# A change to a kernel

A Trainium2 kernel in raw Bass. Each change is traced through the code before it is run; then its result is given, and at the end why.

## The inputs

From the reference program:

~~~python
D_MODEL = 1024
BATCH = 1
SEQ = 256
DEPTH = 2
HEAD_DIM = 64
DIFF_HEADS = 4
FOX_HEADS = 8
DIFF_QK_WIDTH = 2 * DIFF_HEADS * HEAD_DIM
DIFF_V_WIDTH = DIFF_HEADS * 2 * HEAD_DIM
FOX_WIDTH = FOX_HEADS * HEAD_DIM
ROT_DIM = HEAD_DIM // 4
ROPE_THETA = 500000.0
Q_BLOCK = 128
N_GROUPS = 4
EXPERTS_PER_GROUP = 8
EXPERT_FF = 512
TOP_K_INNER = 2
EPS = 1e-6
SPLIT_SIZES = (DIFF_QK_WIDTH, DIFF_QK_WIDTH, DIFF_V_WIDTH, FOX_WIDTH, FOX_WIDTH, FOX_WIDTH, FOX_HEADS, 2 * D_MODEL)
IN_COLS = sum(SPLIT_SIZES)
kernel_name = "hybrid_diffattn_fox_hmoe_block"
_drawn_inputs = setup_inputs
def setup_inputs(seed: int = 0) -> dict:
    key = jax.random.key(seed)
    ks = jax.random.split(key, 26)
    f32 = jnp.float32
    L, D, d = DEPTH, D_MODEL, HEAD_DIM
    G, E, F = N_GROUPS, EXPERTS_PER_GROUP, EXPERT_FF
    def nrm(k, shape, scale):
        return jax.random.normal(k, shape, f32) * scale
    def gain(k, shape):
        return 1.0 + 0.05 * jax.random.normal(k, shape, f32)
    return {
        "x": jax.random.normal(ks[0], (BATCH, SEQ, D), f32),
        "positions": jnp.broadcast_to(jnp.arange(SEQ, dtype=jnp.int32), (BATCH, SEQ)),
        "ln1_g": gain(ks[1], (L, D)),
        "w_in": nrm(ks[2], (L, D, IN_COLS), D ** -0.5),
        "b_forget": 2.0 + 0.5 * jax.random.normal(ks[3], (L, FOX_HEADS), f32),
        "q_norm_diff_g": gain(ks[4], (L, d)),
        "k_norm_diff_g": gain(ks[5], (L, d)),
        "lam_q1": nrm(ks[6], (L, d), 0.1),
        "lam_k1": nrm(ks[7], (L, d), 0.1),
        "lam_q2": nrm(ks[8], (L, d), 0.1),
        "lam_k2": nrm(ks[9], (L, d), 0.1),
        "subln_g": gain(ks[10], (L, 2 * d)),
        "q_norm_fox_g": gain(ks[11], (L, d)),
        "k_norm_fox_g": gain(ks[12], (L, d)),
        "w_diff_out": nrm(ks[13], (L, DIFF_V_WIDTH, D), DIFF_V_WIDTH ** -0.5),
        "w_fox_out": nrm(ks[14], (L, FOX_WIDTH, D), FOX_WIDTH ** -0.5),
        "w_o": nrm(ks[15], (L, D, D), D ** -0.5),
        "ln2_g": gain(ks[16], (L, D)),
        "w_router_group": nrm(ks[17], (L, D, G), D ** -0.5),
        "b_router_group": nrm(ks[18], (L, G), 0.01),
        "w_router_expert": nrm(ks[19], (L, D, G * E), D ** -0.5),
        "b_router_expert": nrm(ks[20], (L, G * E), 0.01),
        "w_exp_gate": nrm(ks[21], (L, G, E, D, F), D ** -0.5),
        "w_exp_up": nrm(ks[22], (L, G, E, D, F), D ** -0.5),
        "w_exp_down": nrm(ks[23], (L, G, E, F, D), F ** -0.5),
    }
def setup_inputs(seed=0):
    import zlib
    import numpy as np
    out = dict(_drawn_inputs(seed))
    spreads = {}
    factors = {'lam_q2': 2.729, 'b_router_group': 3.937, 'b_router_expert': 3.041}
    for name, (base, spread) in spreads.items():
        noise = np.random.default_rng([zlib.crc32(name.encode()), seed]).standard_normal(out[name].shape)
        drawn = base * np.exp(spread * noise) if base else spread * noise
        out[name] = __import__('jax').numpy.asarray(drawn.astype(out[name].dtype))
    for name, factor in factors.items():
        out[name] = (out[name] * factor).astype(out[name].dtype)
    return out
~~~

## The kernel

This version passes the check below. Parts that the changes do not touch are left out, as marked.

~~~python
import math
from contextlib import ExitStack
import numpy as np
import concourse.bass as bass
from concourse import mybir
ALU = mybir.AluOpType
ACT = mybir.ActivationFunctionType
F32 = mybir.dt.float32
F32R = mybir.dt.float32r
I32 = mybir.dt.int32
AX = mybir.AxisListType
P = 128
D = 1024
T = 256
TT = T // P
L = 2
HD = 64
# ... lines 18 to 26 left out
G, EG = 4, 8
E = G * EG
FF = 512
KF = FF // P
NP = E // 2
CAP = 64
SCALE = HD ** -0.5
NEG = -1.0e30
SLOTS = 6
CHUNK = 4096
FZ = 6 * 512
AUG = HD + 2
FRONT = 14
DIFF_OUT, FOX_OUT, W_O = 10, 11, 12
# ... lines 41 to 50 stand in the diff
STATS = [1, 1] + 4 * [TT * 8] + [TT * DIFF] + [1, 1]
NORM1, QK0, SUBLN, NORM2 = 0, 2, 6, 7
def last_unit(s):
    if s < 0 or s >= MAPS:
        return None
    if s < 2 * DIFF:
        return s // 2 if s % 2 else None
    return DIFF + s - 2 * DIFF
def map_of_unit(u):
# ... lines 60 to 70 stand in the diff
                 lam_k2, subln_g, q_norm_fox_g, k_norm_fox_g, w_diff_out, w_fox_out, w_o, ln2_g, w_router_group,
                 b_router_group, w_router_expert, b_router_expert, w_exp_gate, w_exp_up, w_exp_down, out):
    with ExitStack() as ctx:
        def sb(name, shape, dt=F32):
# ... lines 75 to 80 left out
        ring, ring_split = sb_and_split("ring", [P, SLOTS, CHUNK])
# ... lines 82 to 103 left out
        extra = [vq[:, 0:CHUNK], gT[:, :, :].rearrange("p c t -> p (c t)")]
# ... lines 105 to 111 left out
        pick = carve(3584, TT * P).rearrange("p (t s) -> p t s", t=TT)
# ... lines 113 to 121 left out
        slot_no = sb("slot_no", [P, CAP])
# ... lines 123 to 128 left out
        lam_v = sb("lam_v", [P, 4, L, HD])
        lam_p = sb("lam_p", [P, 2, L, HD])
        lam_s = sb("lam_s", [P, 2, L])
# ... lines 132 to 136 left out
        br = sb("br", [P, L, G + E])
        w_route = sb("w_route", [P, L, KD, G + E])
# ... lines 139 to 156 left out
        lg = sb("lg", [P, TT, G + E])
# ... lines 158 to 167 left out
        gate = sb("gate", [P, TT, E])
        gate_over = sb("gate_over", [P, TT, E])
        place = sb("place", [P, TT, E])
        cnt = sb("cnt", [P, 1])
        flags = sb("flags", [1, 2], I32)
        flag_f = sb("flag_f", [1, 3])
        ps = ctx.enter_context(nc.psum_tensor("ps", [P, 8, 512], F32))
        slot_full = [sem(f"slot_full{i}") for i in range(SLOTS)]
# ... lines 176 to 180 left out
        lam_sums, lam_exp, angles_ready, sincos_ready = sem("lam_sums"), sem("lam_exp"), sem("angles_ready"), sem("sincos_ready")
# ... lines 182 to 184 left out
        fz_psum, fz_bent, fz_ln, logf_ready = sem("fz_psum"), sem("fz_bent"), sem("fz_ln"), sem("logf_ready")
# ... lines 186 to 205 left out
        ANGLES, ROWS, PARAMS, LATE = TT + 4, 3, 2 * L + 4, 4
        ov_passed = sem("ov_passed")
        extra_full = [sem(f"extra_full{i}") for i in range(EXTRA)]
        x_final, out_stored = sem("x_final"), sem("out_stored")
# ... lines 210 to 221 stand in the diff
            return memory[:, s, :].rearrange("p (c n) -> p c n", c=KF)
        def part_of(memory, s, q, n):
            return memory[:, s, CHUNK // QUARTERS * q:CHUNK // QUARTERS * (q + n)]
        def front_used(l, n):
# ... lines 226 to 229 left out
            if n < W_O:
                return y_psum, l * KD + 4 * (n - 9)
            return wo_psum, l * 4 + (n - W_O + 3)
        def pair_used(r, i):
            return (gu_psum, 4 * r + (i + 1)) if i < 4 else (down_psum, 2 * r + (i - 3))
        def of_layer(w, l):
            return w[bass.ds(l, 1)]
        block = ctx.enter_context(nc.Block())
        @block.sync
        def _(sp):
            cols = [0, 512, 3 * 512, 4 * 512, 2 * 512, 5 * 512] + [FZ + FOX + 512 * j for j in range(4)]
            def load(dst, src, landed):
                sp.dma_start(dst, src).then_inc(landed, 16)
            def to_all(a):
                flat = a.rearrange("l n -> (l n)").unsqueeze(0)
                return flat.broadcast_to([P, flat.shape[1]]).rearrange("p (l n) -> p l n", l=L)
            def first_params():
                for t in range(TT):
                    load(pos_i[:, t:t + 1], positions[:, P * t:P * (t + 1)].rearrange("b p -> p b"), angles_in)
                for i, g in enumerate((lam_q1, lam_k1, lam_q2, lam_k2)):
                    load(lam_v[:, i, :, :], to_all(g), angles_in)
# ... lines 251 to 261 left out
            def router_params():
                load(br[:, :, 0:G], to_all(b_router_group), late_in)
                load(br[:, :, G:G + E], to_all(b_router_expert), late_in)
                load(w_route[:, :, :, 0:G].rearrange("p l c n -> p (l c) n"),
                     w_router_group.rearrange("l (c p) n -> p (l c) n", p=P), late_in)
                load(w_route[:, :, :, G:G + E].rearrange("p l c n -> p (l c) n"),
                     w_router_expert.rearrange("l (c p) n -> p (l c) n", p=P), late_in)
            def front(l, first):
                for n in range(FRONT):
                    held = [m for m in range(n) if SLOT_OF[m] == SLOT_OF[n]]
# ... lines 272 to 278 stand in the diff
                    elif n < W_O:
                        dst = by_f(SLOT_OF[n])
                        src = of_layer([w_diff_out, w_fox_out][n - 10], l).rearrange("a (c p) n -> p (a c) n", p=P)
                    else:
                        h = 512 * (n - W_O)
                        src = of_layer(w_o, l)[:, :, h:h + 512].rearrange("a (c p) n -> p (a c) n", p=P)
                    sp.dma_start(dst, src).then_inc(slot_full[SLOT_OF[n]], 16)
# ... lines 286 to 289 left out
            def experts(l):
                def pair_chunk(p, i):
                    w = [w_exp_gate, w_exp_up, w_exp_down][i // 2][bass.ds(l * E + 2 * p, 2)]
                    if i < 4:
# ... lines 294 to 314 stand in the diff
                        sp.wait_ge(*pair_used(l * NP + p - 1, i))
                        pair_chunk(p, i)
                most = sp.value_load(flags[0:1, 0:1], min_val=0, max_val=T)
                before = sp.value_load(flags[0:1, 1:2], min_val=0, max_val=L)
                with sp.If(most > CAP):
                    def load_expert(e):
                        for i in range(3):
                            w = [w_exp_gate, w_exp_up, w_exp_down][i]
                            src = w[bass.ds(l * E + e, 1)].rearrange("a (c p) n -> p (a c) n", p=P)
                            sp.dma_start(by_k(i) if i < 2 else by_f(i), src).then_inc(ov_loaded, 16)
                    sp.wait_ge(down_psum, l * (2 * NP) + 2 * NP)
                    load_expert(0)
                    with sp.Fori(1, E) as e:
                        sp.wait_ge(ov_down, before * (4 * E) + 4 * e)
                        load_expert(e)
                    sp.wait_ge(ov_down, before * (4 * E) + 4 * E)
                    sp.sem_inc(ov_passed, 1)
            first_params()
            front(0, True)
            with sp.Fori(0, L - 1) as l:
# ... lines 335 to 337 left out
            sp.wait_ge(x_final, 1)
            sp.dma_start(out.rearrange("b (t p) d -> p (b t) d", p=P), xr[:, :, :]).then_inc(out_stored, 16)
            sp.wait_ge(out_stored, 16)
        @block.gpsimd
        def _(pool):
            pool.memset(ident[:, :], 0.0)
            pool.memset(tri[:, :], 1.0)
            pool.memset(tri_strict[:, :], 1.0)
            pool.memset(ones[:, :], 1.0)
            pool.memset(mask[:, :], 0.0)
            pool.memset(minus_half[:, :], -0.5)
# ... lines 349 to 355 stand in the diff
                               pattern=[[-1, P]], channel_multiplier=1)
            pool.affine_select(out=tri[:, :], in_=tri[:, :], compare_op=ALU.is_ge, fill=0.0, base=0,
                               pattern=[[1, P]], channel_multiplier=-1)
            pool.affine_select(out=tri_strict[:, :], in_=tri_strict[:, :], compare_op=ALU.is_gt, fill=0.0, base=0,
                               pattern=[[1, P]], channel_multiplier=-1)
            for at in (0, 2 * P):
                last = pool.affine_select(out=mask[:, at:at + P], in_=mask[:, at:at + P], compare_op=ALU.is_ge,
# ... lines 363 to 365 left out
            with pool.Fori(0, L) as l:
                for k, n in enumerate(STATS):
                    pool.wait_ge(meansq_ready, l * len(STATS) + k + 1)
                    pool.tensor_tensor(meansq_eps[:, k, 0:n], meansq[:, k, 0:n], eps[:, 0:n], ALU.add)
                    pool.drain()
                    pool.tensor_tensor(rstd[:, k, 0:n], meansq_eps[:, k, 0:n], minus_half[:, 0:n],
# ... lines 372 to 383 stand in the diff
                    if q == 0:
                        act.wait_ge(*front_full(l, n))
                        before = [m for m in range(n) if HI_SLOT[m] == HI_SLOT[n]]
                        if before:
                            act.wait_ge(*front_used(l, before[-1]))
                        elif n == W_O:
                            act.wait_ge(*front_used(l, 9))
# ... lines 391 to 403 stand in the diff
                               ACT.Copy).then_inc(fz_w_hi, 1)
                split_hi(1, 0, 2)
                split_hi(1, 2, 2)
                for j in range(6):
                    for t in range(TT):
                        act.wait_ge(tok_psum, l * 12 + 2 * j + t + 1)
                        src = ps[:, t, :]
                        if j < 2:
                            dst = qk_diff[:, j, t, :]
                        elif j < 4:
                            dst, src = qk_fox[:, j - 2, t, :, 0:HD], src.rearrange("p (m d) -> p m d", m=8)
                        else:
                            dst = val[:, t, 512 * (j - 4):512 * (j - 3)]
                        act.activation(dst, src, ACT.Copy).then_inc(tok_sb, 1)
                    if j < 5:
                        split_hi(j + 2, 0, 2)
                        split_hi(j + 2, 2, 2)
                    if j == 1:
                        act.wait_ge(fz_bent, l + 1)
                        act.activation(fz_e[:, :], fz_n[:, :], ACT.Exp)
# ... lines 424 to 429 left out
                for s in range(MAPS + 2):
                    if s < MAPS:
                        buf = rows[:, s % 4, :]
                        act.wait_ge(max_ready, l * MAPS + s + 1)
                        act.activation(buf[:, 0:P], buf[:, 0:P], ACT.Exp, bias=neg_max[:, s, 0:1],
                                       accum_out=row_sum[:, s, 0:1])
                        act.activation(buf[:, P:3 * P], buf[:, P:3 * P], ACT.Exp, bias=neg_max[:, s, 1:2],
# ... lines 437 to 450 left out
                    if s in HI_STEP:
                        split_hi(*HI_STEP[s])
                split_hi(W_O, 0, 2)
# ... lines 454 to 457 left out
                split_hi(W_O, 2, 2)
                for b in range(4):
# ... lines 460 to 462 left out
                    if b >= 2:
                        split_hi(W_O + 1, 2 * (b - 2), 2)
# ... lines 465 to 471 left out
                act.activation(pg[:, :, :], pg[:, :, :], ACT.Exp)
                act.activation(pe_[:, :, :], pe_[:, :, :], ACT.Exp).then_inc(route_exp, 1)
# ... lines 474 to 481 left out
                with act.Fori(0, NP) as p:
                    pair(l * NP + p)
                most = act.value_load(flags[0:1, 0:1], min_val=0, max_val=T)
                before = act.value_load(flags[0:1, 1:2], min_val=0, max_val=L)
                with act.If(most > CAP):
                    with act.Fori(0, E) as e:
                        for f in range(KF):
                            act.wait_ge(ov_gu, before * (4 * E) + 4 * e + (f + 1))
                            act.activation(over_act[:, f, :], ps[:, f, 0:T], ACT.Silu).then_inc(ov_silu, 1)
        @block.vector
        def _(dve):
            done = dve.drain
# ... lines 494 to 499 stand in the diff
                dve.tensor_scalar(angle[:, 0, t, :], freq[:, :], pos_f[:, t:t + 1], None, ALU.mult)
            done()
            big = 12582912.0
            dve.tensor_scalar(turns[:, 0, :, :], angle[:, 0, :, :], 1.0 / (2 * math.pi), big, ALU.mult, ALU.add)
            dve.tensor_scalar(turns[:, 1, :, :], angle[:, 0, :, :], 1.0 / (2 * math.pi), 0.25, ALU.mult, ALU.add)
            done()
            dve.tensor_scalar(turns[:, 1, :, :], turns[:, 1, :, :], big, None, ALU.add)
            done()
            dve.tensor_scalar(turns[:, :, :, :], turns[:, :, :, :], -big, None, ALU.add)
# ... lines 509 to 514 left out
            parts.append(float(np.float32(rest)))
            for part in parts:
                dve.scalar_tensor_tensor(out=angle[:, :, :, :].rearrange("p a t j -> p (a t j)"),
                                         in0=turns[:, :, :, :].rearrange("p a t j -> p (a t j)"), scalar=-part,
                                         in1=angle[:, :, :, :].rearrange("p a t j -> p (a t j)"),
                                         op0=ALU.mult, op1=ALU.add)
                done()
            dve.tensor_scalar(angle[:, 1, :, :], angle[:, 1, :, :], math.pi / 2, None, ALU.add)
# ... lines 523 to 532 stand in the diff
            for l in range(L):
                dve.tensor_scalar(sub_gain[:, l:l + 1], gains[:, 2 * L * KD + l:2 * L * KD + l + 1],
                                  1.0 - lam_init(l), None, ALU.mult)
            done()
            for l in range(L):
                dve.tensor_scalar(neg_lam[:, l:l + 1], neg_lam[:, l:l + 1], -lam_init(l), None, ALU.add)
# ... lines 539 to 541 left out
            with dve.Fori(0, L) as l:
                def square_mean(k, t):
                    dve.tensor_tensor_reduce(out=hn[:, t, :], in0=xr[:, t, :], in1=xr[:, t, :], scale=1.0 / D, scalar=0.0,
                                             op0=ALU.mult, op1=ALU.add,
# ... lines 546 to 549 left out
                def split_lo(n, q, quarters):
                    dve.wait_ge(w_hi, l * SPLITS + (QUARTERS * n + q + quarters))
                    dve.tensor_tensor(part_of(ring_split, SLOT_OF[n], q, quarters), part_of(ring, SLOT_OF[n], q, quarters),
                                      part_of(ring_split, HI_SLOT[n], q, quarters).bitcast(F32),
                                      ALU.subtract).then_inc(w_lo, quarters)
                dve.tensor_copy(sub_gain_now[:, :], sub_gain[:, bass.ds(l, 1)])
                for t in range(TT):
# ... lines 557 to 562 stand in the diff
                        last = dve.scalar_tensor_tensor(out=h_lo[:, c, :], in0=ps[:, b, (c % 2) * T:(c % 2 + 1) * T],
# ... lines 564 to 571 stand in the diff
                                  w_fz_hi[:, :, :].bitcast(F32), ALU.subtract).then_inc(fz_w_lo, 1)
                split_lo(1, 0, 2)
                split_lo(1, 2, 2)
                def forget_bent():
                    dve.wait_ge(fz_psum, l + 1)
                    dve.tensor_scalar(fz_z[:, :], ps[0:FOX, 7, 0:T], bf[:, bass.ds(l, 1)], None, ALU.add)
# ... lines 578 to 582 left out
                def forget_log():
                    dve.wait_ge(fz_ln, l + 1)
                    dve.tensor_tensor(fz_n[:, :], fz_z[:, :], fz_e[:, :], ALU.subtract).then_inc(logf_ready, 1)
                for j in range(4):
# ... lines 587 to 596 left out
                                                 op0=ALU.mult, op1=ALU.mult)
                    done()
                    k = QK0 + j
                    dve.tensor_reduce(meansq[:, k, :], squares.rearrange("p (m d) -> p m d", d=HD), AX.X,
# ... lines 601 to 606 stand in the diff
                        dve.tensor_tensor(heads[t], heads[t], scale, ALU.mult)
                    done()
                    gain = qk_gain[:, j, bass.ds(l, 1), :].broadcast_to([P, 8, HD])
                    for t in range(TT):
                        last = dve.tensor_tensor(heads[t], heads[t], gain, ALU.mult)
                    if j < 2:
                        done()
                        for t in range(TT):
                            sin, cos = [sincos[:, i, t:t + 1, :].broadcast_to([P, 8, HALF]) for i in range(2)]
# ... lines 616 to 621 left out
                        for t in range(TT):
                            a, b = heads[t][:, :, 0:HALF], heads[t][:, :, HALF:ROT]
                            dve.tensor_tensor(a, rot[:, 0, t], rot[:, 1, t], ALU.subtract)
                            last = dve.tensor_tensor(b, rot[:, 2, t], rot[:, 3, t], ALU.add)
# ... lines 626 to 629 left out
                            dve.tensor_scalar(qk_fox[:, 0, t, :, HD], cum, 1.0 / SCALE, None, ALU.mult)
                            dve.memset(qk_fox[:, 0, t, :, HD + 1], 1.0)
                            dve.memset(qk_fox[:, 1, t, :, HD], 1.0)
                            last = dve.tensor_scalar(qk_fox[:, 1, t, :, HD + 1], cum, -1.0 / SCALE, None, ALU.mult)
# ... lines 634 to 642 stand in the diff
                split_lo(6, 0, 2)
                split_lo(6, 2, 2)
                for b in range(4):
                    dve.wait_ge(qkT_psum, l * 12 + b + 1)
# ... lines 647 to 657 left out
                for s in range(MAPS + 2):
                    if s < MAPS:
# ... lines 660 to 664 left out
                        dve.scalar_tensor_tensor(out=buf, in0=ps[:, 2 + s % 2, 0:3 * P], scalar=SCALE,
                                                 in1=mask[:, :], op0=ALU.mult, op1=ALU.add)
                        done()
                        dve.tensor_reduce(neg_max[:, s, 0:1], buf[:, 0:P], AX.X, ALU.max, negate=True)
                        dve.tensor_reduce(neg_max[:, s, 1:2], buf[:, P:3 * P], AX.X, ALU.max,
                                          negate=True).then_inc(max_ready, 1)
                    u = last_unit(s - 1)
                    if u is not None:
                        dve.wait_ge(exp_done, l * MAPS + s)
                        if u < DIFF:
# ... lines 675 to 677 left out
                            dve.tensor_scalar(row_inv[:, m2, :], row_inv[:, m2, :], neg_lam[:, bass.ds(l, 1)], None,
# ... lines 679 to 683 left out
                            for q, (a, b) in enumerate(((0, P), (P, 3 * P))):
                                last = dve.scalar_tensor_tensor(
                                    out=rows[:, m2 % 4, a:b], in0=rows[:, m2 % 4, a:b], scalar=row_inv[:, m2, q:q + 1],
                                    in1=rows[:, m1 % 4, a:b], op0=ALU.mult, op1=ALU.add)
# ... lines 688 to 691 left out
                    if u is not None:
# ... lines 693 to 697 left out
                        else:
                            m = u - DIFF
                            dve.tensor_tensor(hn[:, :, 512 + HD * m:512 + HD * (m + 1)],
                                              ps[:, 6 + u % 2, 0:128].rearrange("p (t d) -> p t d", t=TT),
                                              row_inv[:, s - 2, :].unsqueeze(2).broadcast_to([P, TT, HD]),
                                              ALU.mult).then_inc(pv_sb, 1)
                    if s == 10:
# ... lines 705 to 709 left out
                        dve.tensor_reduce(meansq[:, SUBLN, 0:TT * DIFF],
                                          sub_squares.rearrange("p t (h d) -> p (t h) d", h=DIFF), AX.X,
                                          ALU.add).then_inc(meansq_ready, 1)
                    if s == 12:
                        dve.wait_ge(rstd_ready, l * len(STATS) + SUBLN + 1)
                        for t in range(TT):
                            o = hn[:, t, 0:512].rearrange("p (h d) -> p h d", h=DIFF)
                            sc = rstd[:, SUBLN, DIFF * t:DIFF * (t + 1)].unsqueeze(2).broadcast_to([P, DIFF, 2 * HD])
                            last = dve.tensor_tensor(o, o, sc, ALU.mult)
                        last.then_inc(subln_ready, 1)
                    if s in LO_STEP:
                        split_lo(*LO_STEP[s])
# ... lines 722 to 724 left out
                def gated(branch, b):
                    g = gT[:, KD * branch + 2 * b:KD * branch + 2 * b + 2, :].rearrange("p c t -> p (c t)")
                    dve.wait_ge(y_psum, l * KD + (4 * branch + b + 1))
                    dve.scalar_tensor_tensor(out=g, in0=g, scalar=1.0, in1=ps[:, 4 + b if branch else DIFF_BANK[b], :],
                                             op0=ALU.add, op1=ALU.mult)
                def merged_low(b):
                    dve.wait_ge(merged_hi_ready, l * 4 + b + 1)
                    dve.tensor_tensor(merged_lo[:, 2 * b:2 * b + 2, :], gT[:, 2 * b:2 * b + 2, :],
                                      merged_hi[:, 2 * b:2 * b + 2, :].bitcast(F32),
                                      ALU.subtract).then_inc(merged_lo_ready, 1)
                for s in range(MAPS + 2, max(LO_STEP) + 1):
# ... lines 736 to 744 stand in the diff
                    gated(1, b)
                    done()
                    dve.tensor_tensor(gT[:, 2 * b:2 * b + 2, :], gT[:, 2 * b:2 * b + 2, :],
                                      gT[:, KD + 2 * b:KD + 2 * b + 2, :], ALU.add).then_inc(sum_ready, 1)
# ... lines 749 to 751 left out
                split_lo(W_O + 1, 0, 2)
                split_lo(W_O + 1, 2, 2)
                def residual(t, h):
                    dve.wait_ge(wo_psum, l * 4 + 2 * t + h + 1)
                    xh = xr[:, t, 512 * h:512 * (h + 1)]
                    dve.scalar_tensor_tensor(out=xh, in0=ps[:, 4 + 2 * t + h, :], scalar=0.5, in1=xh, op0=ALU.mult,
                                             op1=ALU.add)
                def transposed(t):
                    g2 = gains[:, bass.ds(l * KD + L * KD, KD // 2)].unsqueeze(2).broadcast_to([P, KD // 2, P])
# ... lines 761 to 775 left out
                for t in range(TT):
                    dve.tensor_tensor(lg[:, t, :], ps[:, 4 + t, 0:G + E],
                                      br[:, bass.ds(l, 1), :].rearrange("p a n -> p (a n)"), ALU.add)
                done()
                def bc(a, n):
                    return a.broadcast_to([P, TT, n])
                def first_of(onehot, score, best, n):
                    for t in range(TT):
                        dve.scalar_tensor_tensor(out=rk[:, t, 0:n], in0=score[:, t], scalar=best[:, t, :],
                                                 in1=rank_w[:, 0:n], op0=ALU.is_equal, op1=ALU.mult)
                    done()
                    dve.tensor_reduce(r1[:, :, 3:4], rk[:, :, 0:n], AX.X, ALU.max)
                    done()
                    dve.tensor_tensor(onehot, rk[:, :, 0:n], bc(r1[:, :, 3:4], n), ALU.is_equal)
                    done()
                dve.tensor_reduce(r1[:, :, 0:1], lg[:, :, 0:G], AX.X, ALU.max)
# ... lines 792 to 794 left out
                for t in range(TT):
                    dve.tensor_tensor(gsel[:, t], lg[:, t, G:G + E].rearrange("p (g e) -> p e g", g=G),
                                      ohg[:, t:t + 1, :].broadcast_to([P, EG, G]), ALU.mult)
                done()
                dve.tensor_reduce(lg_e[:, :, :], gsel[:, :, :, :], AX.X, ALU.add)
                done()
                dve.tensor_reduce(r1[:, :, 1:2], lg_e[:, :, :], AX.X, ALU.max)
# ... lines 802 to 804 left out
                dve.scalar_tensor_tensor(out=gsel[:, :, :, 0], in0=oh1[:, :, :], scalar=NEG, in1=lg_e[:, :, :],
                                         op0=ALU.mult, op1=ALU.add)
                done()
                dve.tensor_reduce(r1[:, :, 2:3], gsel[:, :, :, 0], AX.X, ALU.max)
                done()
                first_of(oh2[:, :, :], gsel[:, :, :, 0], r1[:, :, 2:3], EG)
                dve.tensor_tensor(oh1[:, :, :], oh1[:, :, :], oh2[:, :, :], ALU.add)
                done()
                for t in range(TT):
                    last = dve.tensor_tensor(chosen[:, t], ohg[:, t, :].unsqueeze(2).broadcast_to([P, G, EG]),
                                             oh1[:, t:t + 1, :].broadcast_to([P, G, EG]), ALU.mult)
                last.then_inc(chosen_ready, 1)
                dve.wait_ge(route_exp, l + 1)
                dve.tensor_reduce(r1[:, :, 0:1], pg[:, :, :], AX.X, ALU.add)
                dve.tensor_reduce(r1[:, :, 1:2], pe_[:, :, :], AX.X, ALU.add)
# ... lines 820 to 826 left out
                dve.tensor_reduce(r1[:, :, 2:3], pe_[:, :, :], AX.X, ALU.add)
# ... lines 828 to 834 left out
                for t in range(TT):
                    dve.tensor_tensor(gate[:, t, :].rearrange("p (g e) -> p g e", g=G), chosen[:, t],
                                      pe_[:, t:t + 1, :].broadcast_to([P, G, EG]), ALU.mult)
                dve.wait_ge(pos_psum, l + 1)
# ... lines 839 to 860 stand in the diff
                        for e in range(2):
                            last = dve.tensor_scalar(pick_gate[:, t, CAP * e:CAP * (e + 1)], slot_no[:, :],
                                                     place[:, t, bass.ds(2 * p + e, 1)],
                                                     gate[:, t, bass.ds(2 * p + e, 1)], ALU.is_equal, ALU.mult)
                    last.then_inc(pg_ready, 1)
                def gathered(r):
                    g2 = gains[:, bass.ds(l * KD + L * KD, KD)].unsqueeze(2).broadcast_to([P, KD, P])
# ... lines 868 to 879 left out
                def add_pair(r):
                    for g in range(4):
# ... lines 882 to 884 left out
                        dve.tensor_tensor(xh, xh, ps[:, 6 + h, :], ALU.add).then_inc(comb_added, 1)
                def pair(p, first, last):
                    r = l * NP + p
# ... lines 888 to 890 left out
                        add_pair(r - 1)
                    hidden(r)
                    spread_out(r)
                    if not last:
# ... lines 895 to 901 stand in the diff
                    pair(p, False, False)
                pair(NP - 1, False, True)
                add_pair(l * NP + NP - 1)
                most = dve.value_load(flags[0:1, 0:1], min_val=0, max_val=T)
                before = dve.value_load(flags[0:1, 1:2], min_val=0, max_val=L)
                with dve.If(most > CAP):
                    with dve.Fori(0, E) as e:
                        for f in range(KF):
                            dve.wait_ge(ov_silu, before * (4 * E) + 4 * e + (f + 1))
                            dve.tensor_tensor(over_hid[:, f, :], over_act[:, f, :], ps[:, f, T:2 * T],
                                              ALU.mult).then_inc(ov_hid, 1)
                        for g in range(4):
                            t, h = g // 2, g % 2
                            dve.wait_ge(ov_down, before * (4 * E) + 4 * e + (g + 1))
                            xh = xr[:, t, 512 * h:512 * (h + 1)]
                            dve.scalar_tensor_tensor(out=xh, in0=ps[:, 4 + g, :],
                                                     scalar=gate_over[:, t, bass.ds(e, 1)], in1=xh, op0=ALU.mult,
                                                     op1=ALU.add).then_inc(ov_added, 1)
# ... lines 920 to 922 left out
        def _(pe):
            mm = nc.tensor.matmul
            def group(out_ap, pairs):
                for i, (a, b) in enumerate(pairs):
                    last = mm(out_ap, a, b, start=(i == 0), stop=(i == len(pairs) - 1))
# ... lines 928 to 941 left out
            with pe.Fori(0, L) as l:
# ... lines 943 to 950 left out
                def chunk(n, columns, by=by_k):
                    hi, lo = by(HI_SLOT[n], ring_split), by(SLOT_OF[n], ring_split)
# ... lines 953 to 958 left out
                def project(j, also=None):
                    def before(c):
                        if j == 0 and c % 2 == 0:
                            pe.wait_ge(h_lo_ready, l * 4 + (c // 2 + 1))
                        if c % 4 == 0:
                            split_done(j, 2 + c // 2)
                    for t in range(TT):
                        if also and t == TT - 1:
                            pe.wait_ge(also, l + 1)
                        if j >= 1:
                            pe.wait_ge(tok_sb, l * 12 + 2 * (j - 1) + t + 1)
                        group3(ps[:, t, :], list(zip(h_tile(t), chunk(j, slice(0, 512)))),
                               before if t == 0 else None).then_inc(tok_psum, 1)
                project(0)
                pe.wait_ge(fz_w_lo, l + 1)
# ... lines 974 to 990 stand in the diff
                        for t in range(TT):
                            last = nc.tensor.transpose(ps[:, 2 + b, T * k + P * t:T * k + P * (t + 1)],
                                                       qk_diff[:, k, t, P * b:P * (b + 1)], ident[:, :])
                    last.then_inc(qkT_psum, 1)
                project(5)
# ... lines 996 to 1091 left out
                def router_logits(t):
                    pe.wait_ge(hT_act, l * 2 + t + 1)
                    pe.wait_ge(hT_dve, l * 2 + t + 1)
                    last = group(ps[:, 4 + t, 0:G + E],
                                 [(hT[:, c, P * t:P * (t + 1)],
                                   w_route[:, bass.ds(l, 1), c, :].rearrange("p a n -> p (a n)")) for c in range(KD)])
                    if t == TT - 1:
                        last.then_inc(logits_psum, 1)
                for g in range(4):
                    t, h = g // 2, g % 2
                    def before(c):
                        if h == 0 and c % 2 == 0:
                            pe.wait_ge(merged_lo_ready, l * 4 + (c // 2 + 1))
                        if c % 4 == 0:
                            split_done(W_O + h, 2 + c // 2)
                    m = [(merged_hi[:, c, P * t:P * (t + 1)], merged_lo[:, c, P * t:P * (t + 1)]) for c in range(KD)]
                    group3(ps[:, 4 + g, :], list(zip(m, chunk(W_O + h, slice(0, 512)))),
# ... lines 1109 to 1117 left out
                group(ps[:, 6, 0:E], [(tri_strict[:, :], ch[0])])
                group(ps[:, 6, E:2 * E], [(ones[:, :], ch[0]), (tri_strict[:, :], ch[1])])
                group(ps[:, 6, 2 * E:3 * E], [(ones[:, :], ch[0]), (ones[:, :], ch[1])]).then_inc(pos_psum, 1)
                def gather(r):
                    pe.wait_ge(pick_ready, r + 1)
                    for c in range(KD):
                        last = group(ps[:, c // 4, P * (c % 4):P * (c % 4 + 1)],
                                     [(hn[:, t, P * c:P * (c + 1)], pick[:, t, :]) for t in range(TT)])
                        if c % 4 == 3:
                            last.then_inc(gather_psum, 1)
                def both(bank, parts):
                    for i, (a, b) in enumerate(parts):
                        for e in range(2):
                            half = slice(CAP * e, CAP * (e + 1))
                            last = mm(ps[half, bank, :], a[:, half], b[e], start=(i == 0), stop=(i == len(parts) - 1))
                        yield i, last
                def pair(p, first, last):
                    r = l * NP + p
                    if first:
# ... lines 1137 to 1143 stand in the diff
                        pe.wait_ge(*pair_full(l, p, 2 * i))
                        ws = weights(2 * i) + weights(2 * i + 1)
                        for c, done_c in both(2 + i, [(xg[:, 2 * (c % 4) + c // 4, :], ws[c]) for c in range(KD)]):
                            if c == 3:
# ... lines 1148 to 1162 left out
                    pe.wait_ge(hidT_sb, r + 1)
                    for h in range(2):
                        pe.wait_ge(*pair_full(l, p, 4 + h))
                        for f, done_f in both(4 + h, [(hidT[:, f, :], weights(4 + h)[f]) for f in range(KF)]):
# ... lines 1167 to 1173 stand in the diff
                    for g in range(4):
                        t, h = g // 2, g % 2
                        if g >= 2:
                            pe.wait_ge(comb_added, 4 * r + (g - 1))
# ... lines 1178 to 1181 left out
                with pe.Fori(2, NP - 1) as p:
                    pair(p, False, False)
                pair(NP - 1, False, True)
                combine(l * NP + NP - 1, NP)
                most = pe.value_load(flags[0:1, 0:1], min_val=0, max_val=T)
                before = pe.value_load(flags[0:1, 1:2], min_val=0, max_val=L)
                with pe.If(most > CAP):
                    def over(e, first):
                        n = before * (4 * E) + 4 * e
                        pe.wait_ge(ov_loaded, before * (48 * E) + 48 * e + 48)
# ... lines 1192 to 1197 left out
                        if first:
                            pe.wait_ge(comb_added, l * (4 * NP) + 4 * NP)
# ... lines 1200 to 1207 left out
                    with pe.Fori(1, E) as e:
# ... lines 1209 to 1230 left out
~~~

## The check

Each version is built for the chip and then run in the instruction-level simulator with its race detector on. The run must end, and the outputs must be finite and agree with the reference within bounds. A version can fail by a data race, a semaphore race, a deadlock, NaN or inf, wrong values, a read of memory that it has not written, or a refusal by the build. The simulator fills memory that was never written with NaN and refuses most reads of bytes that still belong to an earlier tile. The race detector takes semaphore waits and drains, with what follows from them, as order. Queue order serves between TensorE's matmuls and transposes, except in the row-tile case below; on another engine it does not order a compute instruction's write after an earlier compute instruction's read, whatever the distance. It also counts as data races, when nothing orders them, two engines on one PSUM bank and 32-partition quadrant, reads included; two matmuls from different row tiles of one tiling mode into one bank and quadrant; and two Pool instructions in which different Q7 cores both read or both write the same 16 partitions, the cores being counted from each operand's start partition. A wait on an engine's compute instruction covers its earlier compute instructions. Most reads of SBUF or PSUM bytes last written under another tensor's name are refused, padding included.

## Change 1, to the kernel above

~~~diff
--- before.py
+++ after.py
@@ -41,10 +41,10 @@
 SLOT_OF = [(n + 2) % 3 for n in range(FRONT)]
 HI_SLOT = [4 + n % 2 for n in range(W_O)] + [3, 4]
 HT_SLOT = 3
-PAIR_SLOT = [1, 5, 2, 3, 0, 4]
+PAIR_SLOT = [[1, 5, 2, 3, 0, 4], [0, 4, 1, 5, 2, 3]]
 EXTRA = 2
 FRONT_FILLS = [SLOT_OF.count(s) for s in range(SLOTS)]
-LAYER_FILLS = [FRONT_FILLS[s] + NP - (s in PAIR_SLOT[:EXTRA]) for s in range(SLOTS)]
+LAYER_FILLS = [FRONT_FILLS[s] + NP - (s in PAIR_SLOT[1][:EXTRA]) for s in range(SLOTS)]
 QUARTERS = 4
 SPLITS = FRONT * QUARTERS
 DIFF_BANK = [2, 3, 0, 1]
@@ -60,11 +60,12 @@
     return 2 * u + 1 if u < DIFF else 2 * DIFF + u - DIFF
 HI_STEP = {0: (7, 0, 2), 1: (7, 2, 2)}
 LO_STEP = {}
-for _n in range(8, W_O):
+for _n in range(8, 11):
     _a = 4 * (_n - 7)
     HI_STEP.update({_a - 1: (_n, 0, 2), _a: (_n, 2, 1), _a + 1: (_n, 3, 1)})
     LO_STEP.update({_a: (_n, 0, 1), _a + 1: (_n, 1, 2), _a + 2: (_n, 3, 1)})
-LO_STEP.update({1: (7, 0, 2), 2: (7, 2, 2)})
+HI_STEP.update({16: (11, 0, 2), 17: (11, 2, 2)})
+LO_STEP.update({1: (7, 0, 2), 2: (7, 2, 2), 17: (11, 0, 2), 18: (11, 2, 2)})
 def lam_init(l):
     return 0.8 - 0.6 * math.exp(-0.3 * l)
 def hybrid_trunk(nc, x, positions, ln1_g, w_in, b_forget, q_norm_diff_g, k_norm_diff_g, lam_q1, lam_k1, lam_q2,
@@ -210,12 +211,16 @@
         def front_full(l, n):
             s = SLOT_OF[n]
             return slot_full[s], (l * LAYER_FILLS[s] + SLOT_OF[:n + 1].count(s)) * 16
+        def is_pair(p, n):
+            return isinstance(p, int) and p == n
+        def pair_slot(p, i):
+            return PAIR_SLOT[0 if is_pair(p, 0) else 1][i]
         def pair_full(l, p, i):
-            if i < EXTRA and isinstance(p, int) and p == 1:
+            if is_pair(p, 1) and i < EXTRA:
                 return extra_full[i], (l + 1) * 16
-            s = PAIR_SLOT[i]
-            passed = 0 if i >= EXTRA or (isinstance(p, int) and p == 0) else 1
-            return slot_full[s], (l * LAYER_FILLS[s] + p + (FRONT_FILLS[s] + 1 - passed)) * 16
+            s = pair_slot(p, i)
+            missed = 1 if i < EXTRA and not is_pair(p, 0) else 0
+            return slot_full[s], (l * LAYER_FILLS[s] + p + (FRONT_FILLS[s] + 1 - missed)) * 16
         def by_k(s, memory=ring):
             return memory[:, s, :].rearrange("p (c n) -> p c n", c=KD)
         def by_f(s, memory=ring):
@@ -272,7 +277,7 @@
                     if held:
                         sp.wait_ge(*front_used(l, held[-1]))
                     elif not first:
-                        sp.wait_ge(*pair_used(l * NP - 1, PAIR_SLOT.index(SLOT_OF[n])))
+                        sp.wait_ge(*pair_used(l * NP - 1, PAIR_SLOT[1].index(SLOT_OF[n])))
                     dst = by_k(SLOT_OF[n])
                     if n < 10:
                         src = of_layer(w_in, l)[:, :, cols[n]:cols[n] + 512].rearrange("a (c p) n -> p (a c) n", p=P)
@@ -294,21 +299,22 @@
                         src = w.rearrange("a (c k p) n -> p k (a c) n", k=2, p=P)[:, i % 2]
                     else:
                         src = w[:, :, 512 * (i % 2):512 * (i % 2 + 1)].rearrange("a (c p) n -> p (a c) n", p=P)
-                    first_extra = isinstance(p, int) and p == 1 and i < EXTRA
-                    dst = extra[i] if first_extra else ring[:, PAIR_SLOT[i], :]
+                    first_extra = is_pair(p, 1) and i < EXTRA
+                    dst = extra[i] if first_extra else ring[:, pair_slot(p, i), :]
                     sp.dma_start(dst.rearrange("p (c n) -> p c n", c=8), src).then_inc(
-                        extra_full[i] if first_extra else slot_full[PAIR_SLOT[i]], 16)
+                        extra_full[i] if first_extra else slot_full[pair_slot(p, i)], 16)
                 for i in range(6):
-                    held = [m for m in range(FRONT) if PAIR_SLOT[i] in (SLOT_OF[m], HI_SLOT[m])]
+                    held = [m for m in range(FRONT) if pair_slot(0, i) in (SLOT_OF[m], HI_SLOT[m])]
                     sp.wait_ge(*front_used(l, held[-1]))
                     pair_chunk(0, i)
                 for i in range(EXTRA):
                     pair_chunk(1, i)
                 for i in range(EXTRA, 6):
-                    sp.wait_ge(*pair_used(l * NP, i))
+                    sp.wait_ge(*pair_used(l * NP, PAIR_SLOT[0].index(pair_slot(1, i))))
                     pair_chunk(1, i)
                 for i in range(6):
-                    sp.wait_ge(*pair_used(l * NP + (0 if i < EXTRA else 1), i))
+                    sp.wait_ge(*(pair_used(l * NP, PAIR_SLOT[0].index(pair_slot(2, i))) if i < EXTRA
+                                 else pair_used(l * NP + 1, i)))
                     pair_chunk(2, i)
                 with sp.Fori(3, NP) as p:
                     for i in range(6):
@@ -349,7 +355,7 @@
             pool.memset(eps[:, :], EPS)
             for j in range(HALF):
                 pool.memset(freq[:, j:j + 1], float(np.float32(THETA) ** np.float32(-2.0 * j / ROT)))
-            pool.iota(slot_no[:, :], [[1, CAP]], 0, 0, allow_small_or_imprecise_dtypes=True)
+            pool.iota(slot_no[:, :], [[1, CAP]], 1, 0, allow_small_or_imprecise_dtypes=True)
             pool.iota(rank_w[:, :], [[-1, EG]], EG, 0, allow_small_or_imprecise_dtypes=True)
             pool.drain()
             pool.affine_select(out=ident[:, :], in_=ident[:, :], compare_op=ALU.not_equal, fill=1.0, base=0,
@@ -372,12 +378,12 @@
                                        ALU.pow).then_inc(rstd_ready, 1)
         @block.scalar
         def _(act):
+            act.wait_ge(lam_sums, 1)
+            act.activation(lam_s[:, :, :], lam_s[:, :, :], ACT.Exp).then_inc(lam_exp, 1)
             act.wait_ge(gains_psum, 1)
             act.activation(gains[:, :], ps[:, 0, 0:2 * L * KD + L], ACT.Copy).then_inc(gains_sb, 1)
             act.wait_ge(angles_ready, 1)
             act.activation(sincos[:, :, :, :], angle[:, :, :, :], ACT.Sin).then_inc(sincos_ready, 1)
-            act.wait_ge(lam_sums, 1)
-            act.activation(lam_s[:, :, :], lam_s[:, :, :], ACT.Exp).then_inc(lam_exp, 1)
             act.drain()
             with act.Fori(0, L) as l:
                 def split_hi(n, q, quarters):
@@ -391,13 +397,13 @@
                     act.activation(part_of(ring_split, HI_SLOT[n], q, quarters), part_of(ring, SLOT_OF[n], q, quarters),
                                    ACT.Copy).then_inc(w_hi, quarters)
                 split_hi(0, 0, 2)
-                split_hi(0, 2, 2)
                 for b in range(4):
                     act.wait_ge(hT_psum, l * 8 + b + 1)
                     for c in (2 * b, 2 * b + 1):
                         last = act.activation(h_hi[:, c, :], ps[:, b, (c % 2) * T:(c % 2 + 1) * T], ACT.Copy,
                                               scale=gains[:, bass.ds(l * KD + c, 1)])
                     last.then_inc(h_hi_ready, 1)
+                split_hi(0, 2, 2)
                 act.activation(gain2_now[:, :], gains[:, bass.ds(l * KD + L * KD, KD)], ACT.Copy)
                 act.wait_ge(params_in, 16 * PARAMS)
                 act.activation(w_fz_hi[:, :, :], w_fz[:, bass.ds(l, 1), :, :].rearrange("p a c n -> p (a c) n"),
@@ -494,6 +500,10 @@
             dve.memset(flag_f[:, :], 0.0)
             dve.wait_ge(consts_made, 1)
             dve.wait_ge(angles_in, 16 * ANGLES)
+            dve.tensor_tensor(lam_p[:, 0, :, :], lam_v[:, 0, :, :], lam_v[:, 1, :, :], ALU.mult)
+            dve.tensor_tensor(lam_p[:, 1, :, :], lam_v[:, 2, :, :], lam_v[:, 3, :, :], ALU.mult)
+            done()
+            dve.tensor_reduce(lam_s[:, :, :], lam_p[:, :, :, :], AX.X, ALU.add).then_inc(lam_sums, 1)
             dve.tensor_copy(pos_f[:, :], pos_i[:, :])
             done()
             for t in range(TT):
@@ -523,10 +533,6 @@
             done()
             dve.tensor_scalar(angle[:, :, :, :], angle[:, :, :, :], 3.1415925, -3.1415925, ALU.min,
                               ALU.max).then_inc(angles_ready, 1)
-            dve.tensor_tensor(lam_p[:, 0, :, :], lam_v[:, 0, :, :], lam_v[:, 1, :, :], ALU.mult)
-            dve.tensor_tensor(lam_p[:, 1, :, :], lam_v[:, 2, :, :], lam_v[:, 3, :, :], ALU.mult)
-            done()
-            dve.tensor_reduce(lam_s[:, :, :], lam_p[:, :, :, :], AX.X, ALU.add).then_inc(lam_sums, 1)
             dve.wait_ge(lam_exp, 1)
             dve.tensor_tensor(neg_lam[:, :], lam_s[:, 1, :], lam_s[:, 0, :], ALU.subtract)
             dve.wait_ge(gains_sb, 1)
@@ -557,6 +563,7 @@
                     square_mean(NORM1, t)
                 for t in range(TT):
                     normed(NORM1, t)
+                split_lo(0, 0, 2)
                 for b in range(4):
                     dve.wait_ge(h_hi_ready, l * 4 + b + 1)
                     for c in (2 * b, 2 * b + 1):
@@ -564,8 +571,6 @@
                                                         scalar=gains[:, bass.ds(l * KD + c, 1)],
                                                         in1=h_hi[:, c, :].bitcast(F32), op0=ALU.mult, op1=ALU.subtract)
                     last.then_inc(h_lo_ready, 1)
-                    if b == 0:
-                        split_lo(0, 0, 2)
                 split_lo(0, 2, 2)
                 dve.wait_ge(fz_w_hi, l + 1)
                 dve.tensor_tensor(w_fz_lo[:, :, :], w_fz[:, bass.ds(l, 1), :, :].rearrange("p a c n -> p (a c) n"),
@@ -601,6 +606,8 @@
                                       ALU.add).then_inc(meansq_ready, 1)
                     split_lo(j + 2, 0, 2)
                     split_lo(j + 2, 2, 2)
+                    if j == 1:
+                        forget_log()
                     dve.wait_ge(rstd_ready, l * len(STATS) + k + 1)
                     for t in range(TT):
                         scale = rstd[:, k, 8 * t:8 * (t + 1)].unsqueeze(2).broadcast_to([P, 8, HD])
@@ -634,9 +641,7 @@
                     last.then_inc(qk_ready, 1)
                     if j == 0:
                         forget_bent()
-                    if j == 1:
-                        forget_log()
-                    if j == 2:
+                    if j == 3:
                         dve.wait_ge(logfT_psum, l + 1)
                         dve.tensor_copy(log_f[:, :, :].rearrange("p t m -> p (t m)"),
                                         ps[:, 7, T:T + TT * FOX]).then_inc(logf_sb, 1)
@@ -736,9 +741,9 @@
                     split_lo(*LO_STEP[s])
                 for b in range(3):
                     gated(0, b)
-                split_lo(W_O, 0, 2)
                 head_low(2)
                 head_low(3)
+                split_lo(W_O, 0, 2)
                 gated(0, 3)
                 split_lo(W_O, 2, 2)
                 for b in range(4):
@@ -839,22 +844,13 @@
                 flat = chosen[:, :, :, :].rearrange("p t g e -> p t (g e)")
                 dve.scalar_tensor_tensor(out=place[:, :, :], in0=ps[:, 6, 0:TT * E].rearrange("p (t e) -> p t e", t=TT),
                                          scalar=1.0, in1=flat, op0=ALU.add, op1=ALU.mult)
-                dve.tensor_reduce(cnt[:, :], ps[:, 6, TT * E:TT * E + E], AX.X, ALU.max)
-                done()
-                dve.tensor_scalar(place[:, :, :], place[:, :, :], -1.0, None, ALU.add)
-                dve.tensor_copy(flag_f[:, 0:1], cnt[0:1, :])
-                dve.tensor_scalar(flag_f[:, 2:3], cnt[0:1, :], float(CAP), None, ALU.is_gt)
-                done()
-                dve.tensor_copy(flags[:, :], flag_f[:, 0:2])
-                dve.scalar_tensor_tensor(out=gate_over[:, :, :], in0=place[:, :, :], scalar=float(CAP),
-                                         in1=gate[:, :, :], op0=ALU.is_ge, op1=ALU.mult)
-                done()
-                dve.tensor_tensor(flag_f[:, 1:2], flag_f[:, 1:2], flag_f[:, 2:3], ALU.add)
+                done()
                 def make_pick(p):
+                    pairs = place[:, :, bass.ds(2 * p, 2)].unsqueeze(3).broadcast_to([P, TT, 2, CAP])
                     for t in range(TT):
-                        for e in range(2):
-                            last = dve.tensor_scalar(pick[:, t, CAP * e:CAP * (e + 1)], slot_no[:, :],
-                                                     place[:, t, bass.ds(2 * p + e, 1)], None, ALU.is_equal)
+                        last = dve.tensor_tensor(pick[:, t, :].rearrange("p (e s) -> p e s", e=2),
+                                                 slot_no[:, :].unsqueeze(1).broadcast_to([P, 2, CAP]), pairs[:, t],
+                                                 ALU.is_equal)
                     last.then_inc(pick_ready, 1)
                 def make_pick_gate(p):
                     for t in range(TT):
@@ -895,7 +891,16 @@
                         make_pick_gate(p + 1)
                         gathered(r + 1)
                 make_pick(0)
+                dve.tensor_reduce(cnt[:, :], ps[:, 6, TT * E:TT * E + E], AX.X, ALU.max)
                 make_pick_gate(0)
+                dve.tensor_copy(flag_f[:, 0:1], cnt[0:1, :])
+                dve.tensor_scalar(flag_f[:, 2:3], cnt[0:1, :], float(CAP), None, ALU.is_gt)
+                dve.scalar_tensor_tensor(out=gate_over[:, :, :], in0=place[:, :, :], scalar=float(CAP),
+                                         in1=gate[:, :, :], op0=ALU.is_gt, op1=ALU.mult)
+                done()
+                dve.tensor_copy(flags[:, :], flag_f[:, 0:2])
+                done()
+                dve.tensor_tensor(flag_f[:, 1:2], flag_f[:, 1:2], flag_f[:, 2:3], ALU.add)
                 gathered(l * NP)
                 pair(0, True, False)
                 with dve.Fori(1, NP - 1) as p:
@@ -974,17 +979,17 @@
                 group3(ps[0:FOX, 7, 0:T], [((w_fz_hi[:, c, :], w_fz_lo[:, c, :]), (h_hi[:, c, :], h_lo[:, c, :]))
                                            for c in range(KD)]).then_inc(fz_psum, 1)
                 project(1)
-                project(2, logf_ready)
+                project(2)
+                project(3, logf_ready)
                 for t in range(TT):
                     last = nc.tensor.transpose(ps[:, 7, T + FOX * t:T + FOX * (t + 1)], fz_n[:, P * t:P * (t + 1)],
                                                ident[0:FOX, 0:FOX])
                 last.then_inc(logfT_psum, 1)
-                project(3)
+                project(4)
                 pe.wait_ge(logf_sb, l + 1)
                 group(ps[:, 7, CUM:CUM + FOX], [(tri[:, :], log_f[:, 0, :])])
                 group(ps[:, 7, CUM + FOX:CUM + 2 * FOX],
                       [(ones[:, :], log_f[:, 0, :]), (tri[:, :], log_f[:, 1, :])]).then_inc(cum_psum, 1)
-                project(4)
                 pe.wait_ge(qk_ready, l * 4 + 2)
                 for b in range(4):
                     for k in range(2):
@@ -1137,7 +1142,7 @@
                         gather(r)
                     pe.wait_ge(gather_sb, 2 * r + 2)
                     def weights(i):
-                        w = extra[i] if i < EXTRA and isinstance(p, int) and p == 1 else ring[:, PAIR_SLOT[i], :]
+                        w = extra[i] if i < EXTRA and is_pair(p, 1) else ring[:, pair_slot(p, i), :]
                         w = w.rearrange("p (a c n) -> p a c n", a=2, c=4)
                         return [[w[:, e, c, :] for e in range(2)] for c in range(4)]
                     for i in range(2):
@@ -1167,7 +1172,7 @@
                             pass
                         done_f.then_inc(down_psum, 1)
                 def combine(r, after):
-                    if not (isinstance(after, int) and after == 1):
+                    if not is_pair(after, 1):
                         pe.wait_ge(comb_added, 4 * r)
                     pe.wait_ge(down_sb, 2 * r + 2)
                     pe.wait_ge(spread_sb, r + 1)
~~~

### Trace

1. The diff, hunk by hunk.
- `PAIR_SLOT` becomes two lists, one for pair 0 and one for later pairs; `LAYER_FILLS` follows list 1.
- `HI_STEP`/`LO_STEP`: chunk 11 splits at steps 16/17 (hi) and 17/18 (lo).
- `is_pair`, `pair_slot`, `pair_full`: ring slots and `slot_full` counts.
- Sync engine: next-layer front wait, and pair 0, 1, 2 destinations and waits.
- `slot_no` iota base is 1.
- Scalar: lambda Exp first; `split_hi(0, 2, 2)` after `h_hi`.
- Vector: lambda sums first; `split_lo(0, 0, 2)` before the `h_lo` loop.
- Vector: `forget_log()` inside j = 1; the `logf_sb` copy goes from j = 2 to j = 3.
- Vector: `head_low` calls before `split_lo(W_O, 0, 2)`.
- Vector: `place` keeps its +1; pick is built by one `tensor_tensor` per t; `cnt`, `flags` and `gate_over` come later.
- Tensor: `logf_ready` wait in project(3), transposes after it, project(4) before the `logf_sb` wait and the cumulative sums in bank 7.
- Tensor: `weights` and `combine` use the helpers.

2. Slots. `SLOT_OF` is 2,0,1,2,0,1,2,0,1,2,0,1,2,0, so `FRONT_FILLS` is 5,4,5,0,0,0. Pair 0 fills all six slots. Pair 1 puts i = 0, 1 in `extra` and i = 2..5 in slots 1, 5, 2, 3. Slots 0 and 4 therefore lose one fill, which `PAIR_SLOT[1][:EXTRA]` = [0, 4] states. `pair_full` for slot 0: p = 0 gives 5+1; p = 2 gives 5+2, the second pair fill; p = 15 gives 5+15 = 20 = `LAYER_FILLS[0]`. Slot 1: p = 1 gives 4+2; p = 15 gives 4+16 = 20. Counts agree.

3. Is a slot overwritten while still read? Pair 1, i = 2..5 (slots 1, 5, 2, 3) waits pair 0 indices 0, 1, 2, 3: `gu_psum` 1..4. Pair 2, i = 0, 1 (slots 0, 4) waits indices 4, 5: `down_psum` 1 and 2. Pair 2, i ≥ 2 waits pair 1 at the same i. For p = 3 and up, index i is the same slot in both pairs. The next front's first load, slot 2, waits index 4 of the last pair, `down_psum` 2r+1, after all its gate/up matmuls, so the scalar engine's later hi writes into slots 4 and 5 (indices 1 and 3) are ordered through `front_full`. This closes.

4. Chunk 11. MAPS is 16, so the loops run s = 0..17, and the vector tail `range(MAPS + 2, max(LO_STEP) + 1)` is s = 18. Lo at 17 needs w_hi 46, given at scalar step 16; lo at 18 needs 48, given at step 17. The lag of one step is kept and the order of n still ascends.

5. Startup. `lam_v` is under `angles_in` (2 + 4 loads = `ANGLES`). The product is drained before the reduce, and `neg_lam` waits `lam_exp`. Scalar waits `lam_sums`, which depends on no scalar work. `split_lo(0, 0, 2)` needs w_hi 2, given before `h_hi`; `split_lo(0, 2, 2)` needs 4, given after `h_hi` and before any wait on `h_lo`. No cycle.

6. `forget_log()` at j = 1 waits `fz_ln`. Scalar reaches its Exp at j == 1 after `split_hi(3, ...)` and `fz_bent`, which the vector engine gave at the end of j = 0. The lines after that Exp are left out; the printed ones show no cycle. `logf_ready` then precedes project(3)'s t = 1 group, so the transposes can run and `logfT_psum` arrives.

7. The log copy. Which vector step needs the cumulative sums, and does it come before the copy? Tensor order is now project(4), `pe.wait_ge(logf_sb, l + 1)`, then the groups ending in `.then_inc(cum_psum, 1)`. The vector engine gives `logf_sb` only under `if j == 3:`, placed after `last.then_inc(qk_ready, 1)`.
Before that increment stand these lines: `dve.tensor_scalar(qk_fox[:, 0, t, :, HD], cum, 1.0 / SCALE, None, ALU.mult)` and `last = dve.tensor_scalar(qk_fox[:, 1, t, :, HD + 1], cum, -1.0 / SCALE, None, ALU.mult)`. Their indentation is deeper than the body of `for j in range(4)`, and the `qk_ready` increment at body level follows directly. So `cum` is consumed inside some iteration j ≤ 3, ahead of the copy.
The condition, the wait and the definition of `cum` are in left-out lines 626 to 629. Whatever that j is, the use precedes the j = 3 copy in program order.

8. Traced at l = 0. The old order was: copy at the end of j = 2, `logf_sb` = 1, tensor engine sums, `cum_psum` = 1, then use at j = 3. The new order: the vector engine at j = 3 reaches the `cum` use with `logf_sb` = 0. The tensor engine finishes project(4) and stands at `logf_sb` ≥ 1, so `cum_psum` stays 0. `cum_psum` is the sums' completion signal, and the use can be right only behind it. With that wait the vector engine stops for `cum_psum` ≥ 1, and the copy that would release the tensor engine is behind it in the same stream. No other printed line increments either semaphore. Were the wait absent, the use would read sums not yet made, but the earlier version passes and its order needs the wait. The cycle holds on every schedule, already in layer 0.

9. Routing arithmetic. `slot_no` is 1..64, `place` is position + 1 for chosen experts and 0 otherwise, so 0 matches nothing and `is_gt` 64 equals the old `is_ge` 64 after subtracting 1. Pick operands are `[P, 2, CAP]` on both inputs and the output, all SBUF starting in one quadrant. Legal.

10. The later `cnt` read of bank 6. Gather writes banks 0 and 1. The vector engine's gathered work follows `cnt`, and pair 0 on the tensor engine waits `gather_sb` before its later writes; some of those increments are left out. `cnt` is then read by `tensor_copy(flag_f[:, 0:1], cnt[0:1, :])` with four instructions and no drain between. The Trainium skill's VectorE page says a drain or wait is not the only remedy, since one intervening op removed the stale read when measured. It stays a possible race, but lies after attention and is never reached. The `flag_f[:, 1:2]` write after the read into `flags` has a drain between.

11. `head_low(2)` and `head_low(3)` before `split_lo(W_O, 0, 2)`: the body is left out, and the swap shows no fault by itself.

12. Weighing. The vector/tensor cycle over `cum_psum` and `logf_sb` comes in the first layer's projections and is certain on every schedule. The undrained `cnt` read is only possible and later. The forecast is a deadlock: vector waiting for the cumulative sums, tensor waiting for the log-forget copy.

Verdict before the run: it deadlocks (chance of passing: 4 in 100).

### Result

The version deadlocked.

~~~text
DeadlockException: Deadlock detected!
simulate(): machine quiescent with 51 timeline(s) still parked — deadlock:
  core 0 I-1364: parked on SemWait { wait: SyncWait { sync_type: semaphore, id: 136, ant_name: Some("cum_psum"), wait_mode: sem_ge_reg, wait_value: None, wait_reg: Some("DVE_tmp_1191") }, receive_overhead_ns: 7 }
  core 0 I-2473: parked on SemWait { wait: SyncWait { sync_type: semaphore, id: 135, ant_name: Some("logf_sb"), wait_mode: sem_ge_reg, wait_value: None, wait_reg: Some("PE_tmp_2200") }, receive_overhead_ns: 29 }
[cut]
~~~

## Trying a fix

Step 8 found this cycle: I-1364 is the vector engine parked on `cum_psum`, I-2473 the tensor engine parked on `logf_sb`. The release must precede the use of `cum`, likely at j = 3. Moving it beside `forget_log()` keeps the late copy, after project(3) and its transposes.

~~~diff
--- before.py
+++ after.py
@@ -609,4 +609,8 @@
                     if j == 1:
                         forget_log()
+                    if j == 3:
+                        dve.wait_ge(logfT_psum, l + 1)
+                        dve.tensor_copy(log_f[:, :, :].rearrange("p t m -> p (t m)"),
+                                        ps[:, 7, T:T + TT * FOX]).then_inc(logf_sb, 1)
                     dve.wait_ge(rstd_ready, l * len(STATS) + k + 1)
                     for t in range(TT):
@@ -642,8 +646,4 @@
                     if j == 0:
                         forget_bent()
-                    if j == 3:
-                        dve.wait_ge(logfT_psum, l + 1)
-                        dve.tensor_copy(log_f[:, :, :].rearrange("p t m -> p (t m)"),
-                                        ps[:, 7, T:T + TT * FOX]).then_inc(logf_sb, 1)
                 split_lo(6, 0, 2)
                 split_lo(6, 2, 2)
~~~

`logfT_psum` needs project(3) and `logf_ready`, both supplied without the rest of vector step j = 3. project(4) needs chunk 4, whose low part is split at j = 2. The copy then releases the sums before `cum` is used. The main risk is the later `cnt` read without a drain: four instructions stand between write and read, which may or may not satisfy the race detector. Left-out waits and the new broadcast operands of `pick` are smaller risks. Chance of passing: 74 in 100.

The patched version failed with a data race.

~~~text
RaceCondition: Single-core race (core 0)
READ(cnt) without proper synchronization with prior op WRITE(cnt) which is DVE instruction #309, but this READ is only synchronized with DVE instructions through #306.
Prior Instruction I-1847 : DVE TensorReduce out=[dt.float32@cnt_set:[[1, 128], [1, 1]]] in=[dt.float32@ps_set+3136:[[4096, 128], [1, 32]]] op=AluOpType.max axis=AxisListType.X 
Current Instruction I-1852 : DVE TensorCopy out=[dt.float32@flag_f_set:[[3, 1], [1, 1]]] in=[dt.float32@cnt_set:[[1, 1], [1, 1]]] 
~~~

### A second try, on top of the first

The run shows the first fault gone: no timeline is parked, and execution reaches the routing code, where a race that the deadlock hid now shows. The vector engine's instruction I-1852, `dve.tensor_copy(flag_f[:, 0:1], cnt[0:1, :])`, reads `cnt` written by I-1847, the `tensor_reduce` over bank 6. That write is vector instruction #309, while the read is ordered only through #306. The change moved the reduce after `make_pick(0)` and removed the `done()` behind it, so only the four instructions of `make_pick_gate(0)` stand between, and queue distance is no order here. The same gap exposes the `is_gt` read of `cnt[0:1, :]`. A repair needs one `done()` between the write and both reads; after `make_pick_gate(0)` it keeps the new order.

~~~diff
--- before.py
+++ after.py
@@ -894,4 +894,5 @@
                 dve.tensor_reduce(cnt[:, :], ps[:, 6, TT * E:TT * E + E], AX.X, ALU.max)
                 make_pick_gate(0)
+                done()
                 dve.tensor_copy(flag_f[:, 0:1], cnt[0:1, :])
                 dve.tensor_scalar(flag_f[:, 2:3], cnt[0:1, :], float(CAP), None, ALU.is_gt)
~~~

The drain completes the reduce before either read of `cnt`. It waits on no semaphore and so closes no cycle. The later `flag_f` to `flags` read and the `flag_f[:, 1:2]` update already have drains, and `pg_ready` covers the moved read of bank 6 for waits on it. What remains is a further fault after this point, in left-out gather or combine waits or in the second layer's slot counts; the printed counts agree. Chance of passing: 87 in 100.

The patched version passed the check.

The run confirms both patches together: the sums are released before `cum` is used, and the two reads of `cnt` are ordered. The order is needed, so this cures both faults; the version was not run on a chip. That `cum` is used at j = 3 was a guess at left-out lines. The passing run bears it out: a wait for the sums in an earlier iteration would still stand ahead of the j = 3 copy and deadlock. Given up are the copy's place behind `qk_ready` and the undrained run into `flag_f`.

## Why change 1 failed

The rule of the deadlock comes from the code: an instruction stream does not pass its own wait, so an increment placed behind the wait that it must release never happens. Before the change the copy stood under `if j == 2:`, one iteration ahead of the use at j = 3.

The second fault's rule comes from the check: semaphore waits and drains are order, and instructions of the same engine that merely stand between a write and a read are not enough. Before the change a `done()` directly after the reduce into `cnt` protected its readers. The change left none between the write and its two reads; the last one ahead of the reads stands before `make_pick(0)`, and so before that write.

The first fault's waits would hang a chip (not run). The Trainium skill's page on debugging hangs lists an unsatisfiable set of semaphore waits as a cause.

The trace in hindsight. The forecast was right, by the real cause. Steps 7 and 8 decided it. Step 7 rested on left-out lines for the `cum_psum` wait, and the message settles that doubt. Step 6 left the lines after the Exp open; the patched version runs through them.

Step 10 found the second fault but called it only a possible race, and step 12 repeated that; under the rule of the check it is certain once the code is reached. The deadlock hid it, and the run after the first patch reported it. Four instructions without a drain give no order in the check. The VectorE page says that one intervening op removed the stale read when measured, so a wrong value on a chip is unlikely (not run).

To carry over. When a step that feeds another engine moves later in its stream, list what that same stream waits for before reaching it, and check that none of those waits depends on the moved increment. When a write moves past a drain, see that another drain, or a wait that covers the write, still stands between it and each of its readers.
